# A change to a kernel

A Trainium2 kernel in raw Bass. Each change is traced through the code before it is run; then its result is given, and at the end why.

## The inputs

From the reference program:

~~~python
D_MODEL = 2048
BATCH = 1
SEQ = 256
DEPTH = 1
BLOCK = 128
N_BRANCH = 4
BRANCH_W = D_MODEL // 4
A_HEADS = 4
A_HD = BRANCH_W // (2 * A_HEADS)
B_WIDTH = BRANCH_W
B_BLOCKS = 8
B_CONV = 4
B_C = 8.0
C_HEADS = 4
C_HD = BRANCH_W // C_HEADS
D_HEADS = 8
D_KV = 2
D_GROUP = D_HEADS // D_KV
D_HD = BRANCH_W // D_HEADS
WINDOW = 128
D_FF = -(-8 * D_MODEL // (3 * 256)) * 256
IN_SIZES = (
    2 * A_HEADS * A_HD, 2 * A_HEADS * A_HD, 2 * A_HEADS * A_HD,
    B_WIDTH, B_WIDTH,
    C_HEADS * C_HD, C_HEADS * C_HD, C_HEADS * C_HD, C_HEADS,
    D_HEADS * D_HD, D_KV * D_HD, D_KV * D_HD,
    N_BRANCH * D_MODEL,
)
IN_COLS = sum(IN_SIZES)
RMS_EPS = 1e-6
NEG_INF = -1e30
HEAD_DIM = 128
N_MEM = 256
GRID_W = 64
DIL_PAIRS = ((128, 1), (512, 4), (2048, 16))
A_HEADS_PER_GROUP = 2
A_HEADS_2 = A_HEADS_PER_GROUP * len(DIL_PAIRS)
A_BLOCK = 64
B_Q_HEADS = 6
B_KV_HEADS = 2
B_QBLOCK = 128
ROPE_THETA = 10000.0
N_BRANCH_2 = 3
REL_BUCKETS = 32
REL_MAX_DIST = 1024
def setup_inputs(seed=0):
    out = dict(first_inputs(seed))
    for name, value in second_inputs(seed + 1).items():
        if name != "x":
            out[name + "_2"] = value
    return out
def setup_inputs(seed=0):
    import zlib
    import numpy as np
    out = dict(_drawn_inputs(seed))
    spreads = {}
    factors = {'b_gate': 8.0,
     'diff_lk1': 3.684,
     'diff_lq2': 3.863,
     'diff_subln': 5.655,
     'lru_ba': 8.0,
     'lru_bx': 8.0,
     'swa_sinks': 8.0,
     'norm_ffn': 3.802,
     'g_mix_2': 5.373,
     'g_qa_2': 8.0,
     'g_ka_2': 8.0,
     'g_qb_2': 8.0,
     'g_kb_2': 8.0,
     'g_mem_2': 8.0,
     'g_qc_2': 8.0,
     'g_kc_2': 8.0,
     'g_ffn_2': 8.0}
    for name, (base, spread) in spreads.items():
        noise = np.random.default_rng([zlib.crc32(name.encode()), seed]).standard_normal(out[name].shape)
        drawn = base * np.exp(spread * noise) if base else spread * noise
        out[name] = jnp.asarray(drawn.astype(out[name].dtype))
    for name, factor in factors.items():
        out[name] = (out[name] * factor).astype(out[name].dtype)
    return out
~~~

## The kernel

This version passes the check below. Parts that the changes do not touch are left out, as marked.

~~~python
import math
from contextlib import ExitStack
import numpy as np
import concourse.bass as bass
from concourse import mybir
F32 = mybir.dt.float32
F32R = mybir.dt.float32r
BF16 = mybir.dt.bfloat16
ALU = mybir.AluOpType
ACT = mybir.ActivationFunctionType
AX = mybir.AxisListType.X
P = 128
SEQ = 256
D = 2048
KT = D // P
BW = 512
NB = D // BW
# ... lines 18 to 21 left out
RAW_SLOTS, PART_SLOTS = 3, 4
# ... lines 23 to 26 left out
KB = 1024
class Line:
    def __init__(self, sem):
        self.sem, self.count, self.queue, self.seen = sem, 0, [], {}
    def wait(self, *tickets):
        for sem, value in tickets:
            if self.seen.get(sem.name, 0) < value:
                self.seen[sem.name] = value
                self.queue.append(lambda e, s=sem, v=value: e.wait_ge(s, v))
    def run(self, instruction):
        self.queue.append(instruction)
    def do(self, instruction):
        self.count += 1
        self.queue.append(lambda e: instruction(e).then_inc(self.sem, 1))
        return (self.sem, self.count)
# ... lines 42 to 44 left out
class Slot:
    def __init__(self, view):
        self.view, self._users, self.held = view, [], False
    @property
    def users(self):
        return self._users
    @users.setter
    def users(self, tickets):
        self._users, self.held = tickets, False
# ... lines 54 to 78 left out
def build(nc, dram, out):
    ctx = ExitStack()
    with ctx:
        sem_of = {n: ctx.enter_context(nc.semaphore(f"done_{n}")) for n in ("pe", "act", "dve", "pool")}
        pe, act, dve, pool = (Line(sem_of[n]) for n in ("pe", "act", "dve", "pool"))
        sp = Line(None)
        raw_landed = [ctx.enter_context(nc.semaphore(f"raw_landed{i}")) for i in range(RAW_SLOTS)]
        def load(line, to, of, sem_name=None, count=[0]):
            count[0] += 1
            sem = ctx.enter_context(nc.semaphore(sem_name or f"load{count[0]}"))
            line.run(lambda e: e.dma_start(to, of).then_inc(sem, 16))
            return (sem, 16)
        class Port:
            def __init__(self, line, name):
                self.line, self.n = line, 0
                self.sem = ctx.enter_context(nc.semaphore(name))
            def move(self, to, of):
                if self.n:
                    self.line.wait((self.sem, 16 * self.n))
                self.n += 1
                self.line.run(lambda e: e.dma_start(to, of).then_inc(self.sem, 16))
                return (self.sem, 16 * self.n)
# ... lines 101 to 104 left out
        def place(name, shape, dtype, offset):
            return nc.alloc_sbuf_tensor_at(name, [P, *shape], dtype, offset=offset)
        X_AT, RAW_AT = region(16 * KB), region(RAW_SLOTS * 8 * KB)
        HI_AT, LO_AT = region(PART_SLOTS * 4 * KB), region(PART_SLOTS * 4 * KB)
        U_AT, R_AT, Q_AT = region(32 * KB), region(48 * KB), region(48 * KB)
        resid = place("resid", [2, D], F32, X_AT)
# ... lines 111 to 113 left out
        class Split:
# ... lines 115 to 118 left out
            def wrote(self, tiles, tickets, parts=1):
                for k in tiles:
                    self.ready.setdefault(k, []).append(tickets)
# ... lines 122 to 128 stand in the diff
                return self.parts if k in self.ready else 1
        def small(name, shape, dtype=F32):
            size = int(np.prod(shape)) * (4 if dtype != BF16 else 2)
            return place(name, shape, dtype, region((size + 31) // 32 * 32))
        ident = small("ident", [P])
        diag_mask = small("diag_mask", [P])
        ones = small("ones", [SEQ])
        junk = small("junk", [BW], BF16)
        gains = small("gains", [6, KT])
        lru_cols = small("lru_cols", [8, 4])
        stats = small("stats", [192])
        tab1_at = region(3 * KB)
# ... lines 141 to 147 left out
        onehot4 = small("onehot4", [4])
        sink_rows = small("sink_rows", [8])
# ... lines 150 to 157 stand in the diff
                turn[kind] += 1
            slot = slots[turn[kind] % len(slots)]
            turn[kind] += 1
            pe.wait(*slot.users)
            slot.held = True
            return slot
        def matmul(o, w, x, start=True, stop=True):
            pe.run(lambda e: e.matmul(o, w, x, start=start, stop=stop, skip_group_check=True))
        def matmul_done(o, w, x, start=True, stop=True):
            return pe.do(lambda e: e.matmul(o, w, x, start=start, stop=stop, skip_group_check=True))
# ... lines 168 to 172 left out
        def tt(line, o, a, b, op):
            return line.do(lambda e: e.tensor_tensor(o, a, b, op))
        def ts(line, o, a, s1, op0, s2=None, op1=None):
            if op1 is None:
                return line.do(lambda e: e.tensor_scalar(o, a, s1, None, op0))
            return line.do(lambda e: e.tensor_scalar(o, a, s1, s2, op0, op1))
        def stt(o, a, s, b, op0, op1):
            return dve.do(lambda e: e.scalar_tensor_tensor(o, a, s, b, op0, op1))
        def activate(o, a, func, **kw):
            return act.do(lambda e: e.activation(o, a, func, **kw))
        def scaled(o, a, scale):
            return activate(o, a, ACT.Copy, scale=scale)
# ... lines 185 to 196 left out
        def columns(n):
            used_stats[0] += n
            assert used_stats[0] <= 192
            return stats[:, used_stats[0] - n:used_stats[0]]
        junk_written = []
        def square_sum(a, o, ready=()):
            act.wait(*ready, *junk_written)
            junk_written[:] = [activate(junk[:, 0:a.shape[1]], a, ACT.Square, accum_out=o)]
            return junk_written[0]
        def inverse_root(o, squares, n, ready):
            pool.wait(*ready)
# ... lines 208 to 213 stand in the diff
        fill_ones = pool.do(lambda e: e.memset(ones[:, :], 1.0))
        fill_half = pool.do(lambda e: e.memset(minus_half[:, :], -0.5))
        pool.wait(fill_half)
        one_row = pool.do(lambda e: e.memset(table[32:33, :], 1.0))
        pool.wait(one_row)
# ... lines 219 to 232 left out
        def load_next_chunk():
            c = stream["loaded"]
            if c >= len(chunks):
                return
            name, b, k, n, cols = chunks[c]
            slot = c % RAW_SLOTS
            if c >= RAW_SLOTS:
                sp.wait(*last_split[c - RAW_SLOTS])
            raw_loads[slot] += 1
            raw_ticket[c] = (raw_landed[slot], 16 * raw_loads[slot])
            to, of = raw[:, slot, 0:n * cols], dram[name][b, :, k * cols:(k + n) * cols]
            sp.run(lambda e: e.dma_start(to, of).then_inc(raw_landed[slot], 16))
            stream["loaded"] += 1
        def split_next_half():
# ... lines 247 to 258 left out
            if h + 1 == len(halves) or halves[h + 1][0] != c:
                last_split[c] = [t_hi, t_lo]
                load_next_chunk()
            stream["split"] += 1
# ... lines 263 to 277 stand in the diff
            assert (want, kb) == (name, b), (want, kb, name, b)
            stream["block"] += 1
            slot = take("acc", acc)
            v = slot.view
            for j in range(kn // HALF_KT):
# ... lines 283 to 286 left out
                for i in range(HALF_KT):
                    kt = HALF_KT * j + i
                    first, last = kt == 0, kt == kn - 1
                    pe.wait(*left.tickets(kt))
# ... lines 291 to 316 left out
        def put_tile_block(left, src, j, t, gain, ready):
            bank = take("misc", misc)
            pe.wait(*ready, ident_ready)
            done = turn_tiles(bank.view, [src[:, i * P:(i + 1) * P] for i in range(4)])
            o = slice(t * P, (t + 1) * P)
            if gain is None:
                pieces = [(left.hi[:, 4 * j:4 * j + 4, o], left.lo[:, 4 * j:4 * j + 4, o],
                           bank.view[:, :].rearrange("p (a b) -> p a b", a=4), None)]
            else:
                pieces = [(left.hi[:, k, o], left.lo[:, k, o], bank.view[:, (k - 4 * j) * P:(k - 4 * j + 1) * P],
                           gain[:, k:k + 1]) for k in range(4 * j, 4 * j + 4)]
                act.wait(gains_ready)
                dve.wait(gains_ready)
# ... lines 330 to 340 stand in the diff
                     ("head_gain_cols", head_gain_cols[:, :]), ("fox_bias", fox_bias[0:4, :]),
# ... lines 342 to 360 stand in the diff
        dqT, cqT, ckT = spot("dqT", 12, [4, SEQ]), spot("cqT", 16, [4, SEQ]), spot("ckT", 20, [4, SEQ])
        cv, dkT, cfT = spot("cv", 24, [2, BW]), spot("dkT", 28, [SEQ]), spot("cfT", 29, [SEQ])
        dv = spot("dv", 30, [2, P])
        lxT, lgT = spot("lxT", 32, [4, SEQ]), spot("lgT", 36, [4, SEQ])
        y_lru = Split("y_lru", 4, Q_AT + 24 * KB)
        y_diff = Split("y_diff", 4, Q_AT + 32 * KB)
        y_win = Split("y_win", 4, Q_AT + 40 * KB)
# ... lines 368 to 381 stand in the diff
        got_lg = keep(1, lgT)
        def log1p(o, e, s, s2, ready):
            dve.wait(*ready)
            t = ts(dve, s2, e, 2.0, ALU.add)
# ... lines 386 to 393 left out
            for k in (15, 13, 11, 9, 7, 5, 3):
                dve.wait(t)
                t = stt(o, o, 1.0 / k, s2, ALU.add, ALU.mult)
            dve.wait(t)
            t = stt(o, o, 1.0, s, ALU.add, ALU.mult)
# ... lines 399 to 412 stand in the diff
            soft, e, s, s2 = columns(4), columns(4), columns(4), columns(4)
            neg = columns(4)
            t = ts(dve, neg, lru_cols[:, 7, :], -1.0, ALU.mult)
# ... lines 416 to 488 left out
            dve.wait(root, ix)
# ... lines 490 to 501 left out
            t = stt(work[:, :, :], work[:, :, :], 0.5, lgT[:, :, :], ALU.mult, ALU.mult)
            got = split_store([(y_lru.hi[:, :, :], y_lru.lo[:, :, :], work[:, :, :], None)], [t])
# ... lines 504 to 520 stand in the diff
        SPANS = ((0, P), (P, 3 * P))
        def scores(q, k, more=None, ready=()):
            bank = take("misc", misc)
# ... lines 524 to 536 left out
        def exponents(p, src, neg_max, total, ready):
            act.wait(*ready)
            for qt, (a, b) in enumerate(SPANS):
                t = activate(p[:, a:b], src[:, a:b], ACT.Exp, bias=neg_max[:, qt:qt + 1],
                             accum_out=total[:, qt:qt + 1])
# ... lines 542 to 569 left out
        def diff_attention():
            pool.wait(*y_lru.tickets(0))
# ... lines 572 to 575 left out
            dve.wait(ld["subln_col"])
# ... lines 577 to 579 left out
            for h in range(4):
                slope = 2.0 ** (-8.0 * (h + 1) / 4)
                e_done = []
                for m in range(2):
# ... lines 584 to 587 left out
                    dve.wait(done, ld["c_dist_a"], *p.users, lam_ready)
# ... lines 589 to 628 left out
                c = scaled(y.view[:, :, :], o[:, 0:SEQ].rearrange("p (a b) -> p a b", a=2), 1.0)
                bank.users = [c]
                root = inverse_root(ss, ss, P, [t])
                yield
# ... lines 633 to 638 stand in the diff
                y.users = [done]
                act.wait(gain_ready)
                bank.users = split_store([(y_diff.hi[:, h, :], y_diff.lo[:, h, :], bank.view[:, 0:SEQ], sub_gain)],
# ... lines 642 to 644 left out
        def window_attention():
            neg_sink, es = columns(8), columns(4)
            dve.wait(ld["sinks"])
            ns_ready = ts(dve, neg_sink, sink_rows[:, :], -1.0, ALU.mult)
            for j in range(4):
                pTs = []
                for kv in range(2):
# ... lines 652 to 655 left out
                    nm, total = attn_stats[kv][:, 0:2], attn_stats[kv][:, 2:4]
                    bank, done = scores(dqT[rows, j, :], dkT[rows, :], ready=[*got_dq, got_dk])
                    dve.wait(done, ld["c_dist_d"], *p.users)
# ... lines 659 to 667 left out
                    t = tt(dve, total, total, es[:, 2 * kv:2 * kv + 2], ALU.add)
                    dve.wait(t)
                    t = dve.do(lambda e, total=total: e.reciprocal(total, total))
# ... lines 671 to 676 stand in the diff
                    yield
                bank = take("misc", misc)
                pe.wait(*pTs, got_dv)
# ... lines 680 to 689 left out
        def forget_attention():
# ... lines 691 to 694 left out
            dve.wait(got_cf, ld["fox_bias"], *y_diff.tickets(3), fill_ones, ld["c_onehot4"])
# ... lines 696 to 716 left out
            for h in range(4):
                p, pT = prob[h % 2], probT[h % 2]
                nm, total = attn_stats[h % 2][:, 0:2], attn_stats[h % 2][:, 2:4]
# ... lines 720 to 732 left out
                t = dve.do(lambda e, total=total: e.reciprocal(total, total))
# ... lines 734 to 739 stand in the diff
                bank = take("misc", misc)
                pe.wait(t, *got_cv)
                hs = slice(h * P, (h + 1) * P)
# ... lines 743 to 747 left out
                bank.users = split_store([(y_fox.hi[:, h, :], y_fox.lo[:, h, :], bank.view[:, 0:SEQ], None)], [done])
# ... lines 749 to 763 stand in the diff
                for c in range(NB):
                    gate = gate_slots[(n * NB + c) % 2]
                    bias_ready = read_gate.before(n, c, gate)
                    slot, done = stream_block(f"w_gates{suffix}", n * NB + c, left)
# ... lines 768 to 771 left out
                    cs = slice(c * BW, (c + 1) * BW)
# ... lines 773 to 783 left out
        gate_slots = [Slot(spot(f"gate{i}", 4 * i, [2, BW], Q_AT)) for i in range(2)]
        mixed = spot("mixed", 8, [2, D], Q_AT)
# ... lines 786 to 798 stand in the diff
        def mixed_to_left(left, pending):
            def after(c, m):
                def move():
# ... lines 802 to 808 stand in the diff
            mixed, gate_slots, BiasedGates(), mixed_to_left(merged, None))
        def residual_blocks(name, left, scale, squares, nxt, gain, extra=None):
            got = []
            for j in range(NB):
                slot, done = stream_block(name, j, left)
                cs = slice(j * BW, (j + 1) * BW)
# ... lines 815 to 821 left out
                if squares is not None:
                    act.wait(m)
                    for t in range(2):
                        s = square_sum(resid[:, t, cs], squares[:, NB * t + j:NB * t + j + 1])
                    got.append(s)
                    if nxt is not None:
                        def move(j=j, m=m, cs=cs):
# ... lines 829 to 843 stand in the diff
            for part, blocks in enumerate(FF_PARTS):
                hidden = Split(f"hidden_{down_n}{part}", 4 * FF_PARTS[0], R_AT)
                moves = []
                for j in range(blocks):
# ... lines 848 to 864 left out
                    def move(j=j, m=m, sig=sig, hidden=hidden):
                        for t in range(2):
                            put_tile_block(hidden, sig.view[:, t, :], j, t, None, [m])
                            if t:
# ... lines 869 to 875 stand in the diff
                block += blocks
            return ready
        v_left = Split("v", KT, U_AT)
        squares1 = columns(8)
        ready = residual_blocks("w_out", merged, 0.5, squares1, v_left, gains[:, 1, :])
        silu = [Slot(spot(f"silu{i}", 4 * i, [2, BW], Q_AT)) for i in range(2)]
        def ffn_rows(squares, ready):
            r = columns(2)
            half_r, half_r2 = columns(2), columns(2)
            root = row_root(squares, r, ready)
            dve.wait(root)
# ... lines 887 to 895 left out
        after_mix = merged.tickets(KT - 1)
        def memory_in():
            got = []
            for j in range(NB):
                for t in range(2):
                    b = mem_blocks[(2 * j + t) % 2]
                    pool.wait(*b.users, *after_mix)
                    t_in = mem_port[(2 * j + t) % 2].move(b.view[:, :], dram["mem"][t, :, j * BW:(j + 1) * BW])
                    yield
                    yield
                    act.wait(t_in, *after_mix)
                    s = square_sum(b.view[:, :], mem_squares[:, NB * t + j:NB * t + j + 1])
                    put_tile_block(mem_left, b.view, j, t, gains[:, 5, :], [t_in])
                    b.users = [s, *mem_left.ready[4 * j][-1]]
                    got.append(s)
                    yield
            mem_root.append(row_root(mem_squares, r_mem, got))
        mem_root = []
# ... lines 914 to 929 stand in the diff
        root = row_root(squares2, r1, ready)
        def block_norm():
            got = []
            u2_read = [t for k in range(KT) for t in u2.tickets(k)]
            for j in range(NB):
                row = final_row[j % 2]
                pool.wait(*row.users, *[t for k in range(KT) for t in mem_left.tickets(k)])
                r_in = row_port[j % 2].move(
                    row.view[:, :], dram["norm_final"][0:1, j * BW:(j + 1) * BW].partition_broadcast(P))
                dve.wait(r_in, root, *u2_read)
                act.wait(*u2_read)
                cs = slice(j * BW, (j + 1) * BW)
# ... lines 942 to 947 left out
                got.append(s)
                yield
            back = row_root(squares2, r2, got)
            dve.wait(back)
# ... lines 952 to 958 stand in the diff
        stage_m = [Slot(spot(f"stage_m{i}", 44 + 2 * i, [BW], Q_AT)) for i in range(2)]
# ... lines 960 to 969 stand in the diff
        dve.wait(ld["head_gain_cols"])
        q_gain = columns(4)
        q_gain_ready = ts(dve, q_gain, head_gain_cols[:, :], scale128, ALU.mult)
# ... lines 973 to 976 left out
        def head_norms(stages, heads, staged):
            rotary = heads[0][0] in ("qb", "kb")
            for t in range(2):
                st, ss = stages[t], head_ss[t]
                v4 = st.view[:, :].rearrange("p (a b) -> p a b", a=4)
                act.wait(staged[t], *turned.users)
                sq = activate(turned.view[:, :], st.view[:, :], ACT.Square)
                dve.wait(sq)
# ... lines 985 to 987 left out
                root = inverse_root(ss, ss, P, [s])
                yield
                dve.wait(root)
                s = tt(dve, v4, v4, ss.unsqueeze(2).to_broadcast([P, 4, P]), ALU.mult)
                src = st
                if rotary:
# ... lines 994 to 1008 left out
                    dve.wait(s, *turned.users)
# ... lines 1010 to 1015 left out
                    m2 = tt(dve, rope_work[:, :, :], x1, cos, ALU.mult)
                    dve.wait(m1, m2)
# ... lines 1018 to 1024 stand in the diff
                src.users = [done]
                act.wait(done, q_gain_ready, ld["head_gain_cols"])
# ... lines 1027 to 1039 left out
        def project_heads(name, b, left, row_scale, ready, stages, heads):
            slot, done = stream_block(name, b, left)
            if stages[0] in stage_task:
                finish(stage_task[stages[0]])
            act.wait(*ready, done)
            staged = []
            for t in range(2):
                act.wait(*stages[t].users)
# ... lines 1048 to 1054 stand in the diff
            act.wait(*ready, done)
            got = []
            for to, c0, b0, n in spans:
# ... lines 1058 to 1066 left out
        rr = r12_ready
        qc_task = project_heads("w_in2", 0, u2, r12, rr, stage, [("qc", i) for i in range(4)])
        prob2 = [Slot(spot(f"prob2_{i}", 40 + 2 * i, [2, SEQ])) for i in range(2)]
        prob2T = [Slot(spot(f"prob2T_{i}", 44 + 2 * i, [2, SEQ])) for i in range(2)]
        y_cross = Split("y_cross", 4, Q_AT + 36 * KB)
# ... lines 1072 to 1078 stand in the diff
                nm, total = stat2[h % 2][:, 0:2], stat2[h % 2][:, 2:4]
                bank = take("misc", misc)
                pe.wait(*ready())
                for qt in range(2):
                    t = matmul_done(bank.view[:, qt * SEQ:(qt + 1) * SEQ], q[:, h, qt * P:(qt + 1) * P], k[:, kv, :],
                                    start=qt == 0)
                s = bank.view[:, :].rearrange("p (a b) -> p a b", a=2)
                dve.wait(t)
                t = dve.do(lambda e, nm=nm, s=s: e.tensor_reduce(nm, s, AX, ALU.max, negate=True))
                act.wait(t, *p.users)
                for qt in range(2):
                    t = activate(p.view[:, qt, :], s[:, qt, :], ACT.Exp, bias=nm[:, qt:qt + 1],
                                 accum_out=total[:, qt:qt + 1])
                bank.users = [t]
                yield
                dve.wait(t)
                t = dve.do(lambda e, total=total: e.reciprocal(total, total))
# ... lines 1096 to 1101 stand in the diff
                p.users = [done]
                yield
# ... lines 1104 to 1109 stand in the diff
                    done = matmul_done(bank.view[:, 0:SEQ], v[:, st, kv * P:(kv + 1) * P], pT.view[:, st, :],
                                       st == 0, st == 1)
                pT.users = [done]
                yield
# ... lines 1114 to 1166 stand in the diff
                hh, qt = divmod(i, 2)
                p = probd[i % 2]
                pool.wait(*p.users, *table_out)
# ... lines 1170 to 1175 left out
            for i in range(4):
# ... lines 1177 to 1180 left out
                nm, total = stat2[i % 2][:, 0:1], stat2[i % 2][:, 2:3]
# ... lines 1182 to 1196 left out
                dve.wait(t)
                t = dve.do(lambda e, total=total: e.reciprocal(total, total))
# ... lines 1199 to 1204 stand in the diff
                    done = turn_tiles(bank.view, [flat[:, (3 * half + n) * P:(3 * half + n + 1) * P] for n in range(3)])
                    act.wait(done, *pT.users)
                    c = scaled(pT.view[:, :, :, :].rearrange("p a b c -> p (a b c)")[:, 384 * half:384 * (half + 1)],
# ... lines 1208 to 1213 left out
                for n in range(6):
                    g, st = divmod(n, 2)
# ... lines 1216 to 1219 left out
                o = slice(qt * P, (qt + 1) * P)
                bank.users = split_store([(y_dil.hi[:, hh, o], y_dil.lo[:, hh, o], bank.view[:, 0:P], None)], [done])
# ... lines 1222 to 1233 stand in the diff
                return [g]
# ... lines 1235 to 1241 stand in the diff
        mix("2", u2, [(y_cross, 4, cross_task), (y_gqa, 6, gqa_task), (y_dil, 2, dil_task)],
            mixed, gate_slots, ScaledGates(), mixed_to_left(merged2, None))
        v2 = Split("v2", KT, U_AT)
        squares3 = columns(8)
        ready = residual_blocks("w_out2", merged2, 0.5, squares3, v2, gains[:, 4, :])
# ... lines 1247 to 1250 left out
        def store(j, m):
            sp.wait(m)
            cs = slice(j * BW, (j + 1) * BW)
# ... lines 1254 to 1260 stand in the diff
        block = ctx.enter_context(nc.Block())
        block.sync(sp.emit)
# ... lines 1263 to 1285 left out
    onehots = np.zeros((3, 33, 512), np.float32)
# ... lines 1287 to 1290 left out
        onehots[g, 32] = np.where(valid, 0.0, MASKED)
# ... lines 1292 to 1308 left out
    aq, ak, av, bx, bg, cq, ck, cv, cf, dq, dk, dv, gz = (w[:, a:b] for a, b in zip(at[:-1], at[1:]))
# ... lines 1310 to 1341 left out
    qa, ka, va, qb, kb, vb, qc, gz = (w[:, x:y] for x, y in zip(at[:-1], at[1:]))
# ... lines 1343 to 1362 left out
    dram = {n: nc.dram_tensor(f"in_{n}", v.shape, mybir.dt.from_np(v.dtype), kind="ExternalInput").ap()
            for n, v in arrays.items()}
    dram["scratch_bias"] = nc.dram_tensor("scratch_bias", (6, P, BW), F32, kind="Internal").ap()
    out = nc.dram_tensor("out_tokens", (2, P, D), F32, kind="ExternalOutput").ap()
    build(nc, dram, out)
    got = run_bass_kernel_spmd(nc, [{f"in_{n}": v for n, v in arrays.items()}], core_ids=[0])
    return got.results[0]["out_tokens"].reshape(1, SEQ, D)
~~~

## The check

Each version is built for the chip and then run in the instruction-level simulator with its race detector on. The run must end, and the outputs must be finite and agree with the reference within bounds. A version can fail by a data race, a semaphore race, a deadlock, NaN or inf, wrong values, a read of memory that it has not written, or a refusal by the build. The simulator fills memory that was never written with NaN and refuses most reads of bytes that still belong to an earlier tile. The race detector takes semaphore waits and drains, with what follows from them, as order. Queue order serves between TensorE's matmuls and transposes, except in the row-tile case below; on another engine it does not order a compute instruction's write after an earlier compute instruction's read, whatever the distance. It also counts as data races, when nothing orders them, two engines on one PSUM bank and 32-partition quadrant, reads included; two matmuls from different row tiles of one tiling mode into one bank and quadrant; and two Pool instructions in which different Q7 cores both read or both write the same 16 partitions, the cores being counted from each operand's start partition. A wait on an engine's compute instruction covers its earlier compute instructions. Most reads of SBUF or PSUM bytes last written under another tensor's name are refused, padding included.

## Change 1, to the kernel above

~~~diff
--- before.py
+++ after.py
@@ -122,7 +122,7 @@
                     self.parts = parts
             def tickets(self, k):
                 while len(self.ready.get(k, ())) < self.parts_of(k):
-                    assert background, "a left operand that nobody writes"
+                    assert movers or tasks, "a left operand that nobody writes"
                     step_background()
                 return [t for group in self.ready[k] for t in group]
             def parts_of(self, k):
@@ -150,8 +150,8 @@
         table = small("table", [6])
         minus_half = small("minus_half", [16])
         assert at[0] <= nc.sbuf_usable_end, (at[0], nc.sbuf_usable_end)
-        acc = [Slot(ctx.enter_context(nc.psum_tensor(f"acc{i}", [P, 2, BW], F32))) for i in range(3)]
-        misc = [Slot(ctx.enter_context(nc.psum_tensor(f"misc{i}", [P, BW], F32))) for i in range(2)]
+        acc = [Slot(ctx.enter_context(nc.psum_tensor(f"acc{i}", [P, 2, BW], F32))) for i in range(2)]
+        misc = [Slot(ctx.enter_context(nc.psum_tensor(f"misc{i}", [P, BW], F32))) for i in range(4)]
         turn = {"acc": 0, "misc": 0}
         def take(kind, slots):
             while slots[turn[kind] % len(slots)].held:
@@ -208,6 +208,11 @@
             t = ts(pool, o, squares, 1.0 / n, ALU.mult, EPS, ALU.add)
             pool.wait(t)
             return tt(pool, o, o, minus_half[:, 0:o.shape[1]], ALU.pow)
+        def row_root(squares, o, ready):
+            total = columns(2)
+            dve.wait(*ready)
+            t = dve.do(lambda e: e.tensor_reduce(total, squares.rearrange("p (t j) -> p t j", j=NB), AX, ALU.add))
+            return inverse_root(o, total, D, [t])
         const_ready = [load(pool, t[:, :] if len(t.shape) == 2 else t[:, :, :], dram[n], f"ld_{n}")
                        for t, n in ((ident, "c_ident"), (gains, "gains"))]
         ident_ready, gains_ready = const_ready
@@ -263,15 +268,16 @@
         def split_ahead(h):
             while stream["split"] < min(h + AHEAD + 1, len(halves)):
                 split_next_half()
-        background = []
+        movers, tasks = [], []
         def step_background():
-            if background:
-                try:
-                    next(background[0])
-                except StopIteration:
-                    background.pop(0)
+            for lane in (movers, tasks):
+                if lane and not lane[0].gi_running:
+                    try:
+                        next(lane[0])
+                    except StopIteration:
+                        lane.pop(0)
         def finish(task):
-            while task in background:
+            while task in movers or task in tasks:
                 step_background()
         def stream_block(name, b, left, feature_major=0):
             want, kb, k0, kn, cols = plan[stream["block"]]
@@ -330,11 +336,13 @@
             bank.users = split_store(pieces, [done])
             left.wrote(range(4 * j, 4 * j + 4), bank.users, parts=2)
         lhs = Split("u", KT, U_AT)
-        x_ready = []
-        for t in range(2):
-            x_ready.append(load(sp, resid[:, t, :], dram["x"][t], f"ld_x{t}"))
-        for _ in range(RAW_SLOTS):
-            load_next_chunk()
+        x_ready = {}
+        for j in range(NB):
+            for t in range(2):
+                cs = slice(j * BW, (j + 1) * BW)
+                x_ready[t, j] = load(sp, resid[:, t, cs], dram["x"][t, :, cs], f"ld_x{t}_{j}")
+            if j < RAW_SLOTS:
+                load_next_chunk()
         ld = {}
         for n, v in (("c_diag_mask", diag_mask[:, :]), ("c_dist_a", dist_a[:, :]), ("c_dist_d", dist_d[:, :]),
                      ("lru_cols", lru_cols[:, :, :]), ("subln_col", subln_col[:, :]),
@@ -342,19 +350,34 @@
                      ("c_onehot4", onehot4[0:4, :]), ("table", table[0:32, :])):
             ld[n] = load(pool, v, dram[n], f"ld_{n}")
         ld["sinks"] = load(pool, sink_rows[:, :], dram["sinks"].partition_broadcast(P), "ld_sinks")
-        scaled_x = place("scaled_x", [2, D], F32, Q_AT)
-        squares = columns(2)
-        r_mix = columns(2)
-        for t in range(2):
-            act.wait(x_ready[t])
-            big_junk = place(f"big_junk{t}", [D], F32, R_AT + t * 8 * KB)
-            sq = activate(big_junk[:, :], resid[:, t, :], ACT.Square, accum_out=squares[:, t:t + 1])
-            root = inverse_root(r_mix[:, t:t + 1], squares[:, t:t + 1], D, [sq])
-            for j in range(NB):
-                dve.wait(root, x_ready[t])
-                cs = slice(j * BW, (j + 1) * BW)
-                m = ts(dve, scaled_x[:, t, cs], resid[:, t, cs], r_mix[:, t:t + 1], ALU.mult)
-                put_tile_block(lhs, scaled_x[:, t, cs], j, t, gains[:, 0, :], [m])
+        squares0, r_mix = columns(8), columns(2)
+        diag_r = place("diag_r", [2, P], F32, Q_AT)
+        r_rows = place("r_rows", [SEQ], F32, Q_AT + KB)
+        def first_rows():
+            got = [square_sum(resid[:, t, j * BW:(j + 1) * BW], squares0[:, NB * t + j:NB * t + j + 1], [x_ready[t, j]])
+                   for j in range(NB) for t in range(2)]
+            yield
+            root = row_root(squares0, r_mix, got)
+            dve.wait(root, ident_ready)
+            for t in range(2):
+                m = ts(dve, diag_r[:, t, :], ident[:, :], r_mix[:, t:t + 1], ALU.mult)
+            yield
+            bank = take("misc", misc)
+            pe.wait(m, fill_ones)
+            for t in range(2):
+                done = matmul_done(bank.view[:, t * P:(t + 1) * P], ones[:, 0:P], diag_r[:, t, :], start=t == 0)
+            act.wait(done)
+            bank.users = [scaled(r_rows[:, :], bank.view[:, 0:SEQ], 1.0)]
+            r_ready0.extend([root, *bank.users])
+        r_ready0 = []
+        for j in range(NB):
+            def move(j=j):
+                for t in range(2):
+                    put_tile_block(lhs, resid[:, t, j * BW:(j + 1) * BW], j, t, gains[:, 0, :], [x_ready[t, j]])
+                yield
+            movers.append(move())
+        rows_task = first_rows()
+        movers.append(rows_task)
         def spot(name, kb, shape, base=R_AT, dtype=F32):
             return place(name, shape, dtype, base + int(kb * KB))
         aqT, akT, av = spot("aqT", 0, [4, SEQ]), spot("akT", 4, [4, SEQ]), spot("av", 8, [2, BW])
@@ -368,14 +391,16 @@
         y_fox = Split("y_fox", 4, R_AT + 40 * KB)
         def keep(b, to, feature_major=True, scale=1.0):
             slot, done = stream_block("w_in", b, lhs, feature_major=4 if feature_major else 0)
-            act.wait(done)
+            finish(rows_task)
             got = []
             for i in range(2):
-                o = to[:, 2 * i:2 * i + 2, :] if feature_major else to[:, i, :]
-                a = slot.view[:, i, :]
                 if feature_major:
-                    a = a.rearrange("p (a b) -> p a b", a=2)
-                got.append(scaled(o, a, scale))
+                    dve.wait(done, *r_ready0)
+                    got.append(stt(to[:, 2 * i:2 * i + 2, :], slot.view[:, i, :].rearrange("p (a b) -> p a b", a=2),
+                                   scale, r_rows[:, :].unsqueeze(1).to_broadcast([P, 2, SEQ]), ALU.mult, ALU.mult))
+                else:
+                    act.wait(done, *r_ready0)
+                    got.append(scaled(to[:, i, :], slot.view[:, i, :], r_mix[:, i:i + 1]))
             slot.users = got
             return got
         got_lx = keep(0, lxT)
@@ -399,14 +424,13 @@
             dve.wait(t)
             return ts(dve, o, o, 2.0, ALU.mult)
         def lru():
-            xc, gate_w = spot("xc", 0, [4, SEQ], Q_AT), spot("lru_gate_w", 4, [8, P], Q_AT)
+            xc, gate_w = spot("xc", 0, [4, SEQ], Q_AT + 24 * KB), spot("lru_gate_w", 4, [8, P], Q_AT)
             decay, drive = spot("decay", 8, [4, SEQ], Q_AT), spot("drive", 12, [4, SEQ], Q_AT)
             work = spot("lru_work", 16, [4, SEQ], Q_AT)
             work2 = spot("lru_work2", 20, [4, SEQ], Q_AT)
-            pool.wait(*lhs.tickets(KT - 1))
             w_ready = load(pool, gate_w[:, :, :], dram["lru_gate_w"], "ld_lru_gate_w")
             cols_ready = ld["lru_cols"]
-            dve.wait(*got_lx, *got_lg, cols_ready, *lhs.tickets(KT - 1))
+            dve.wait(*got_lx, *got_lg, cols_ready)
             act.wait(*got_lx, cols_ready)
             half_bias = columns(8)
             hb = [ts(dve, half_bias[:, 4 * g:4 * g + 4], lru_cols[:, 5 + g, :], 0.5, ALU.mult) for g in range(2)]
@@ -504,17 +528,18 @@
             y_lru.wrote(range(4), got)
             yield
         lru_task = lru()
-        background.append(lru_task)
+        tasks.append(lru_task)
         got_aq = keep(2, aqT, scale=64 ** -0.5)
         got_ak = keep(3, akT)
         got_av = keep(4, av, feature_major=False)
         slot, done = stream_block("w_in_misc", 0, lhs, feature_major=2)
-        act.wait(done)
-        got_dk = scaled(dkT[:, :], slot.view[:, 0, 0:SEQ], 1.0)
-        got_cf = scaled(cfT[:, :], slot.view[:, 0, SEQ:2 * SEQ], 1.0)
-        got_dv = scaled(dv[:, :, :], slot.view[:, 1, 0:SEQ].rearrange("p (a b) -> p a b", a=2), 1.0)
-        slot.users = [got_dv]
-        finish(lru_task)
+        dve.wait(done, *r_ready0)
+        act.wait(done, *r_ready0)
+        got_dk = tt(dve, dkT[:, :], slot.view[:, 0, 0:SEQ], r_rows[:, :], ALU.mult)
+        got_cf = tt(dve, cfT[:, :], slot.view[:, 0, SEQ:2 * SEQ], r_rows[:, :], ALU.mult)
+        for t in range(2):
+            got_dv = scaled(dv[:, t, :], slot.view[:, 1, t * P:(t + 1) * P], r_mix[:, t:t + 1])
+        slot.users = [got_cf, got_dv]
         prob = [Slot(spot(f"prob{i}", 32 + 1.5 * i, [384])) for i in range(2)]
         probT = [Slot(spot(f"probT{i}", 35 + 1.5 * i, [384])) for i in range(2)]
         y_tok = [Slot(spot(f"y_tok{i}", 38 + i, [2, P])) for i in range(2)]
@@ -633,6 +658,7 @@
                 dve.wait(root, c)
                 for qt in range(2):
                     pools = t = ts(dve, y.view[:, qt, :], y.view[:, qt, :], ss[:, qt:qt + 1], ALU.mult)
+                yield
                 bank = take("misc", misc)
                 pe.wait(t)
                 done = turn_tiles(bank.view, [y.view[:, 0, :], y.view[:, 1, :]])
@@ -671,6 +697,7 @@
                     dve.wait(t)
                     for qt, (a, b) in enumerate(SPANS):
                         t = ts(dve, p.view[:, a:b], p.view[:, a:b], total[:, qt:qt + 1], ALU.mult)
+                    yield
                     t, read = turn_probs(p.view, pT, [t])
                     p.users = [read]
                     pTs.append(t)
@@ -734,6 +761,7 @@
                 dve.wait(t)
                 for qt, (a, b) in enumerate(SPANS):
                     t = ts(dve, p.view[:, a:b], p.view[:, a:b], total[:, qt:qt + 1], ALU.mult)
+                yield
                 t, read = turn_probs(p.view, pT, [t])
                 p.users = [read]
                 yield
@@ -749,15 +777,15 @@
                 y_fox.wrote([h], bank.users)
                 yield
         diff_task = diff_attention()
-        background.append(diff_task)
+        tasks.append(diff_task)
         got_dq = keep(5, dqT, scale=64 ** -0.5)
         win_task = window_attention()
-        background.append(win_task)
+        tasks.append(win_task)
         got_cq = keep(6, cqT, scale=128 ** -0.5)
         got_ck = keep(7, ckT)
         got_cv = keep(8, cv, feature_major=False)
         fox_task = forget_attention()
-        background.append(fox_task)
+        tasks.append(fox_task)
         def mix(suffix, left, branches, mixed, gate_slots, read_gate, after):
             last = {}
             for n, (y, tiles, task) in enumerate(branches):
@@ -786,13 +814,14 @@
         bias_port = Port(pool, "bias_landed")
         class BiasedGates:
             def before(self, n, c, gate):
-                pool.wait(*gate.users, *y_lru.tickets(0))
+                pool.wait(*gate.users, *y_lru.tickets(0), *got_ck, got_cf)
                 row = dram["b_gate"][0:1, (n * NB + c) * BW:(n * NB + c + 1) * BW]
                 return bias_port.move(gate.view[:, 0, :], row.partition_broadcast(P))
             def evacuate(self, slot, done, gate, bias_ready):
                 dve.wait(done, bias_ready)
                 for t in (1, 0):
-                    s = tt(dve, gate.view[:, t, :], slot.view[:, t, :], gate.view[:, 0, :], ALU.add)
+                    s = stt(gate.view[:, t, :], slot.view[:, t, :], r_mix[:, t:t + 1], gate.view[:, 0, :],
+                            ALU.mult, ALU.add)
                 slot.users = [s]
                 act.wait(s)
                 return [activate(gate.view[:, :, :], gate.view[:, :, :], ACT.Tanh, scale=0.5)]
@@ -802,7 +831,7 @@
                     for t in range(2):
                         put_tile_block(left, mixed[:, t, c * BW:(c + 1) * BW], c, t, None, [m])
                         yield
-                background.append(move())
+                movers.append(move())
             return after
         merged = Split("m", KT, R_AT)
         mix("", lhs, [(y_lru, 4, lru_task), (y_diff, 4, diff_task), (y_win, 4, win_task), (y_fox, 4, fox_task)],
@@ -829,15 +858,10 @@
                             for t in range(2):
                                 put_tile_block(nxt, resid[:, t, cs], j, t, gain, [m])
                                 yield
-                        background.append(move())
+                        movers.append(move())
                 if extra:
                     extra(j, m)
             return got
-        def row_root(squares, o, ready):
-            total = columns(2)
-            dve.wait(*ready)
-            t = dve.do(lambda e: e.tensor_reduce(total, squares.rearrange("p (t j) -> p t j", j=NB), AX, ALU.add))
-            return inverse_root(o, total, D, [t])
         def ffn(names, left, half_r, half_r2, r_ready, squares, nxt, gain, extra=None):
             gate_n, up_n, down_n = names
             block = 0
@@ -869,7 +893,7 @@
                                 sig.users = hidden.ready[4 * j][-1]
                             yield
                     moves.append(move())
-                    background.insert(0, moves[-1])
+                    movers.append(moves[-1])
                 last = part == len(FF_PARTS) - 1
                 ready = residual_blocks(down_n, hidden, 1.0, squares if last else None,
                                         nxt, gain, extra if last else None)
@@ -914,16 +938,41 @@
         gain12 = columns(16)
         dve.wait(gains_ready)
         gain12_ready = tt(dve, gain12, gains[:, 2, :], gains[:, 3, :], ALU.mult)
-        mem_task = memory_in()
+        toeplitz = dram["scratch_bias"]
+        onehots, rows_out = spot("onehots", 44, [BW], Q_AT), spot("bias_rows", 46, [BW], Q_AT)
+        spread = place("table_spread", [6, P], F32, tab1_at)
+        onehot_port, store_port = Port(pool, "onehots_landed"), Port(pool, "bias_rows_stored")
+        table_out, spread_read = [], []
+        def bias_table():
+            dve.wait(one_row, ld["table"], *y_diff.tickets(3), *y_win.tickets(3))
+            wide = dve.do(lambda e: e.tensor_copy(spread[0:33, :, :],
+                                                  table[0:33, :].unsqueeze(2).to_broadcast([33, 6, P])))
+            done = None
+            for h in range(6):
+                if h % 2 == 0:
+                    pool.wait(*([done] if done else after_mix))
+                    t = onehot_port.move(onehots[0:33, :], dram["c_onehots"][h // 2])
+                    yield
+                    yield
+                bank = take("misc", misc)
+                pe.wait(t, wide)
+                done = matmul_done(bank.view[:, :], spread[0:33, h, :], onehots[0:33, :])
+                act.wait(done, *after_mix, *table_out[-1:])
+                c = scaled(rows_out[:, :], bank.view[:, :], 1.0)
+                bank.users = [c]
+                pool.wait(c)
+                table_out.append(store_port.move(toeplitz[h], rows_out[:, :]))
+                yield
+                yield
+            spread_read.append(done)
+        mem_task, table_task = memory_in(), bias_table()
         u2 = Split("u2", KT, U_AT)
         act.wait(gain12_ready)
         squares2 = columns(8)
-        background.append(mem_task)
+        tasks.extend([mem_task, table_task])
         ready = ffn(("w_ffn_gate", "w_ffn_up", "w_ffn_down"), v_left, half_r, half_r2, r_ready,
                     squares2, u2, gain12)
-        finish(mem_task)
-        while background:
-            step_background()
+        finish(table_task)
         r1, r2, r12 = columns(2), columns(2), columns(2)
         final_row = [Slot(spot(f"final_row{i}", 40 + 2 * i, [BW], Q_AT)) for i in range(2)]
         row_port = [Port(pool, f"final_row_landed{i}") for i in range(2)]
@@ -952,7 +1001,7 @@
             r12_ready.append(tt(dve, r12, r1, r2, ALU.mult))
         r12_ready = []
         norm_task = block_norm()
-        background.append(norm_task)
+        movers.append(norm_task)
         qaT, kaT, va = spot("qaT", 0, [6, SEQ]), spot("kaT", 6, [6, SEQ]), spot("va", 12, [2, 6 * P])
         qbT, kbT, vb = spot("qbT", 18, [6, SEQ]), spot("kbT", 24, [2, SEQ]), spot("vb", 26, [2, 2 * P])
         qcT, kcT, vc = spot("qcT", 28, [4, SEQ]), spot("kcT", 32, [4, SEQ]), spot("vc", 36, [2, BW])
@@ -960,10 +1009,12 @@
         stage = [Slot(spot(f"stage{i}", 2 * i, [BW], Q_AT)) for i in range(2)]
         turned = Slot(spot("turned", 4, [BW], Q_AT))
         rope_work = spot("rope_work", 6, [4, 64], Q_AT)
-        pool.wait(*y_diff.tickets(3), *y_win.tickets(3))
+        pool.wait(*spread_read)
         tab_ready = [load(pool, rope[:, :, :, :], dram["c_rope"], "ld_rope"),
                      load(pool, head_gain_rows[:, :, :].rearrange("p a b -> p (a b)"),
                           dram["head_gain_rows"].partition_broadcast(P), "ld_head_gain_rows")]
+        for st in stage_m:
+            st.users = [table_out[-1], *spread_read]
         head_ss = [columns(4), columns(4)]
         gain_col = {}
         scale128 = 128 ** -0.5
@@ -1018,7 +1069,7 @@
                     s = tt(dve, outs[:, :, :, 1], outs[:, :, :, 1], rope_work[:, :, :], ALU.add)
                     st.users = [s]
                     src = turned
-                    yield
+                yield
                 bank = take("misc", misc)
                 pe.wait(s)
                 done = turn_tiles(bank.view, [src.view[:, i * P:(i + 1) * P] for i in range(4)])
@@ -1048,7 +1099,7 @@
                 staged.append(scaled(stages[t].view[:, :], slot.view[:, t, :], row_scale[:, t:t + 1]))
             slot.users = staged
             task = stage_task[stages[0]] = head_norms(stages, heads, staged)
-            background.insert(0, task)
+            movers.append(task)
             return task
         def project_values(name, b, left, row_scale, ready, spans):
             slot, done = stream_block(name, b, left)
@@ -1072,7 +1123,9 @@
         y_gqa = Split("y_gqa", 6, Q_AT + 24 * KB)
         y_dil = Split("y_dil", 2, Q_AT + 44 * KB)
         stat2 = [columns(4), columns(4)]
-        def dense_attention(n_heads, q, k, v, group, y, ready):
+        def dense_attention(n_heads, q, k, v, group, y, norms, ready):
+            while norms in movers:
+                yield
             for h in range(n_heads):
                 kv = h // group
                 p, pT = prob2[h % 2], prob2T[h % 2]
@@ -1096,6 +1149,7 @@
                 dve.wait(t)
                 for qt in range(2):
                     t = ts(dve, p.view[:, qt, :], p.view[:, qt, :], total[:, qt:qt + 1], ALU.mult)
+                yield
                 bank = take("misc", misc)
                 pe.wait(t)
                 done = turn_tiles(bank.view, [p.view[:, qt, st * P:(st + 1) * P] for st in range(2) for qt in range(2)])
@@ -1104,6 +1158,7 @@
                 act.wait(done, *pT.users)
                 t = scaled(pT.view[:, :, :], bank.view[:, :].rearrange("p (a b) -> p a b", a=2), 1.0)
                 bank.users = [t]
+                yield
                 bank = take("misc", misc)
                 pe.wait(t)
                 for st in range(2):
@@ -1114,53 +1169,25 @@
                 bank.users = split_store([(y.hi[:, h, :], y.lo[:, h, :], bank.view[:, 0:SEQ], None)], [done])
                 y.wrote([h], bank.users)
                 yield
-        cross_task = dense_attention(4, qcT, kcT, vc, 1, y_cross,
+        cross_task = dense_attention(4, qcT, kcT, vc, 1, y_cross, qc_task,
                                      lambda: [*head_ready["qc"], *head_ready["kc"], *got_vc])
-        background.append(cross_task)
+        tasks.append(cross_task)
         project_heads("w_in2", 1, u2, r12, rr, stage, [("qb", j) for j in range(4)])
-        project_heads("w_in2", 2, u2, r12, rr, stage, [("qb", 4), ("qb", 5), ("kb", 0), ("kb", 1)])
+        kb_task = project_heads("w_in2", 2, u2, r12, rr, stage, [("qb", 4), ("qb", 5), ("kb", 0), ("kb", 1)])
         got_vb = project_values("w_in2", 3, u2, r12, rr, [(vb, 0, 0, 2 * P), (va, 0, 2 * P, 2 * P)])
-        gqa_task = dense_attention(6, qbT, kbT, vb, 3, y_gqa,
+        gqa_task = dense_attention(6, qbT, kbT, vb, 3, y_gqa, kb_task,
                                    lambda: [*head_ready["qb"], *head_ready["kb"], *got_vb])
-        background.append(gqa_task)
+        tasks.append(gqa_task)
         got_va = got_vb + project_values("w_in2", 4, u2, r12, rr, [(va, 2 * P, 0, BW)])
         heads_a = [("qa", i) for i in range(6)] + [("ka", i) for i in range(6)]
         for g in range(3):
             a_task = project_heads("w_in2", 5 + g, u2, r12, rr, stage, heads_a[4 * g:4 * g + 4])
-        finish(a_task)
-        toeplitz = dram["scratch_bias"]
-        onehots = spot("onehots", 0, [BW], Q_AT)
-        rows_out = spot("bias_rows", 2, [BW], Q_AT)
-        spread = spot("table_spread", 4, [6, P], Q_AT)
-        def bias_table():
-            users = [*stage[0].users, *stage[1].users, *turned.users]
-            dve.wait(one_row, ld["table"], *users)
-            wide = dve.do(lambda e: e.tensor_copy(spread[0:33, :, :],
-                                                  table[0:33, :].unsqueeze(2).to_broadcast([33, 6, P])))
-            stores, done = [], wide
-            for h in range(6):
-                if h % 2 == 0:
-                    pool.wait(*users, done)
-                    t = onehot_port.move(onehots[0:33, :], dram["c_onehots"][h // 2])
-                bank = take("misc", misc)
-                pe.wait(t, wide)
-                done = matmul_done(bank.view[:, :], spread[0:33, h, :], onehots[0:33, :])
-                act.wait(done, *users, *stores)
-                c = scaled(rows_out[:, :], bank.view[:, :], 1.0)
-                bank.users = [c]
-                pool.wait(c)
-                stores = [store_port.move(toeplitz[h], rows_out[:, :])]
-                yield
-            table_out.extend(stores)
-        onehot_port, store_port = Port(pool, "onehots_landed"), Port(pool, "bias_rows_stored")
-        table_out = []
-        table_task = bias_table()
-        background.append(table_task)
-        finish(table_task)
         probd = [Slot(spot(f"probd{i}", 28 + 3 * i, [3, SEQ])) for i in range(2)]
         probdT = [Slot(spot(f"probdT{i}", 34 + 3 * i, [3, 2, P])) for i in range(2)]
         skew_port = [Port(pool, f"bias_landed{i}") for i in range(2)]
         def dilated_attention():
+            while a_task in movers:
+                yield
             pool.wait(*y_cross.tickets(3))
             bias_in = {}
             def fetch(i):
@@ -1199,6 +1226,7 @@
                 dve.wait(t)
                 t = ts(dve, flat, flat, total, ALU.mult)
                 yield
+                yield
                 for half in range(2):
                     bank = take("misc", misc)
                     pe.wait(t)
@@ -1222,12 +1250,13 @@
                 y_dil.wrote([hh], bank.users, parts=2)
                 yield
         dil_task = dilated_attention()
-        background.append(dil_task)
+        tasks.append(dil_task)
         class ScaledGates:
             def before(self, n, c, gate):
                 return None
             def evacuate(self, slot, done, gate, _):
-                act.wait(done, *gate.users, half_r12_ready, *gates_free)
+                finish(a_task)
+                act.wait(done, *gate.users, half_r12_ready, *[u for s in (*stage, turned) for u in s.users])
                 for t in range(2):
                     g = activate(gate.view[:, t, :], slot.view[:, t, :], ACT.Tanh, scale=half_r12[:, t:t + 1])
                 slot.users = [g]
@@ -1235,7 +1264,6 @@
         half_r12 = columns(2)
         dve.wait(*r12_ready)
         half_r12_ready = ts(dve, half_r12, r12, 0.5, ALU.mult)
-        gates_free = [*table_out]
         for g in gate_slots:
             g.users = []
         merged2 = Split("m2", KT, R_AT)
@@ -1254,7 +1282,7 @@
             for t in range(2):
                 stored.append(load(sp, out[t, :, cs], resid[:, t, cs], f"stored{j}_{t}"))
         ffn(("w_ffn_gate2", "w_ffn_up2", "w_ffn_down2"), v2, half_r, half_r2, r_ready, None, None, None, store)
-        while background:
+        while movers or tasks:
             step_background()
         assert stream["half"] == len(halves)
         sp.wait(*stored)
~~~

### Trace

1. Hunks in order.
- `tickets`: the assert names `movers or tasks`.
- PSUM: `acc` 3→2, `misc` 2→4.
- `row_root` moves up.
- `background` becomes two lanes with a `gi_running` test.
- x is loaded in 8 pieces, one semaphore each.
- `scaled_x` and `big_junk` go; `diag_r` (Q+0..1K), `r_rows` (Q+1..2K) and `first_rows` come.
- `keep` multiplies by r on evacuation.
- `xc` moves to Q+24K; lru waits on `lhs.tickets` go.
- The misc block is scaled by r; `finish(lru_task)` goes.
- Yields are added in the attentions.
- The bias gates use `r_mix`.
- Movers are appended, not inserted first.
- `bias_table` moves into the first FFN, with onehots Q+44K, rows Q+46K and spread at `tab1_at`.
- Rope waits and `stage_m.users` change; `dense_attention` and `dilated_attention` spin on their norms; `ScaledGates` waits on stage users.

2. PSUM space. `acc` is 2 × 4 KiB = 4 banks and `misc` is 4 × 2 KiB = 4 banks, 8 in all, which is exactly what the Trainium skill gives per partition. `take` skips held slots. Main code holds an acc slot until it sets `slot.users`; two in the FFN (gate and up) would still fit. No printed generator takes acc.

3. Can the scheduler spin for ever at build? A head that is running is skipped and the other lane still moves, so nesting is at most two deep. Only the frame that called `next` pops, and nothing is inserted at index 0 any more. Diff needs `y_lru.tickets(0)`, and lru stands before it in `tasks`. Fox needs y_diff, also earlier. `block_norm` needs u2, whose moves stand before it in `movers`, and mem_left, complete because `finish(table_task)` implies mem_task was popped. The spins `while norms in movers: yield` return control, and each step also advances movers. It ends. Every ticket waited on was already emitted, so a cycle among instructions cannot form.

4. First rows. Movers are move(0..3), then `rows_task`. `stream_block("w_in", 0)` calls `tickets(0)`; the step emits both transposes of j=0, each after `x_ready[t, 0]`. By kt=12 move(3) has run. The last step of that `stream_block` emits eight `square_sum`s into columns NB*t+j, the same layout `row_root` rearranges. `dve.wait(root, ident_ready)` precedes the two `diag_r` writes, and `pe.wait(m, fill_ones)` covers both by the later one. ones.T @ diag_r puts r of each token on all partitions. The second matmul has start=False at fresh columns: the first cleared the bank's bits, so it overwrites. `r_rows` takes 256 columns after `act.wait(done)`.

5. Is the algebra intact? u is now x·gain and r is applied later. Feature-major output has tokens along the free axis, so `r_rows` broadcast over two tiles is right. Token-major output uses `r_mix[:, i:i+1]`. In the misc block dv columns t*P.. belong to token tile t, as the old rearrange had it. The gate gets slot·r + bias, then tanh. The order t=1, t=0 reads the bias in half 0 before overwriting it. Every printed consumer of lhs is scaled.

6. Operands. `scalar_tensor_tensor` on DVE has one PSUM tensor input and one in SBUF; the skill allows at most one from PSUM. `tensor_tensor` for dk and cf is the same. ACT Copy with a column scale is already used in `project_heads`.

7. Bank conflict in the misc block? DVE reads `slot.view[:, 0]`, ACT reads `slot.view[:, 1]`; each is 512 fp32, its own bank. `slot.users = [got_cf, got_dv]`: the later DVE ticket covers dk, the last ACT ticket covers both halves of dv.

8. Changed writers. lx, lg, aq, ak, dq, cq, ck are now written by DVE. `dve.wait(*got_lx, *got_lg, ...)` and `act.wait(*got_lx, ...)` remain. ACT does not wait on got_lg in print; whether it reads lgT directly is in left-out lines. The printed use `stt(work, work, 0.5, lgT...)` is DVE. `scores` waits on got_dq and got_dk through PE, and fox through `dve.wait(got_cf, ...)`.

9. Removed waits on x. DVE once waited on x_ready and later updates resid. Now root follows the DVE reduction, which waits on all eight ACT squares, which wait on all eight loads, so the writes are ordered after the loads. The PE transposes precede the u tickets and all of w_in after block 0.

10. Lru memory. `gate_w` at Q+4..8K formerly overlaid `scaled_x`, so its wait on lhs had a reason; nothing now lives there. `xc` at Q+24..28K overlays `y_lru.hi`. The hi store waits on t, the last DVE op, behind `dve.wait(root, ix)`; DVE reads of xc precede t, and gate matmuls feed root and ix. A PE or pool reader not feeding those would be in left-out lines. y_lru is written whole, so PE reads its own name.

11. r_rows lifetime. Gate slot 0 (Q+0..4K) covers diag_r and r_rows. The bias DMA waits `*y_lru.tickets(0), *got_ck, got_cf`. The order of the blocks that read `r_rows` is 0,1,2,3, misc, 5,6,7; the last DVE reader is ck, whose ticket covers the rest. Slot 1 covers gate_w, freed by y_lru.

12. Without `finish(lru_task)`, prob/probT/y_tok at R+32..40K still overlay lxT and lgT. Main writes only dqT, cqT, ckT, cv at 12..28K; diff is emitted after lru by lane order. Diff begins with waits partly left out, which the diff does not touch.

13. bias_table. `spread` is 6·128·4 = 3072 B, all of `tab1_at`. DVE waits on y_diff and y_win, whose own DVE tickets follow the table reads. h=0: pool waits after_mix, loads onehots; ACT waits after_mix, since Q+44..48K was y_win; store 1. h=1: ACT waits `table_out[-1:]`. h=2: pool waits the h=1 matmul, then reloads. h=5: last store, and `spread_read` gets the last matmul. The port waits for its own earlier transfer, so thresholds 16..96 are unambiguous.

14. Reuse. `pool.wait(*spread_read)` precedes rope, and through `wide` implies the old y_diff/y_win waits. stage_m (44, 46) gets the last store and last matmul; `act.wait(*stages[t].users)` uses them. Dil fetches wait on `*table_out`.

15. Gates of mix 2 at Q+0..8K cover stage, turned and rope_work. `finish(a_task)` runs before the user lists are read. Stage users are PE transposes. rope_work was last touched by DVE for kb, and the later square reads behind the a-heads' transposes are DVE ops after it. Ordered.

16. FIFO movers. Hidden moves write R after their PE transposes, issued after earlier readers of R; the skill says matmuls complete in program order. Merged moves need the last branch's y, hence all attentions. Silu users are set in the same order as slots.

17. Stats columns grow by 8 (squares 2→8, total 2) against 192. Printed requests sum near 160, but several are left out, so the total cannot be formed. Semaphores grow by six.

18. Weighing. No printed line leads to a failure. The riskiest new access is the gate DMA over `r_rows`, closed by `*got_ck`; next is `xc` under y_lru.hi, closed by the split's wait on t. The residue is the column count and left-out lru lines. The forecast is that it passes.

Verdict before the run: it passes the check (chance of passing: 80 in 100).

### Result

The version passed the check.

## Why change 1 passed

A near version read memory that it had not written, or went out of bounds:

~~~text
RuntimeError: Attempt to read data for sbuf tensor qcT_140 (id: 97) accessed memory that's potentially conflicting with
  - hidden_w_ffn_down1_lo_131 (line 106, 
~~~

From that version to this one:

~~~diff
--- before.py
+++ after.py
@@ -1124,5 +1124,7 @@
         y_dil = Split("y_dil", 2, Q_AT + 44 * KB)
         stat2 = [columns(4), columns(4)]
-        def dense_attention(n_heads, q, k, v, group, y, ready):
+        def dense_attention(n_heads, q, k, v, group, y, norms, ready):
+            while norms in movers:
+                yield
             for h in range(n_heads):
                 kv = h // group
@@ -1168,11 +1170,11 @@
                 y.wrote([h], bank.users)
                 yield
-        cross_task = dense_attention(4, qcT, kcT, vc, 1, y_cross,
+        cross_task = dense_attention(4, qcT, kcT, vc, 1, y_cross, qc_task,
                                      lambda: [*head_ready["qc"], *head_ready["kc"], *got_vc])
         tasks.append(cross_task)
         project_heads("w_in2", 1, u2, r12, rr, stage, [("qb", j) for j in range(4)])
-        project_heads("w_in2", 2, u2, r12, rr, stage, [("qb", 4), ("qb", 5), ("kb", 0), ("kb", 1)])
+        kb_task = project_heads("w_in2", 2, u2, r12, rr, stage, [("qb", 4), ("qb", 5), ("kb", 0), ("kb", 1)])
         got_vb = project_values("w_in2", 3, u2, r12, rr, [(vb, 0, 0, 2 * P), (va, 0, 2 * P, 2 * P)])
-        gqa_task = dense_attention(6, qbT, kbT, vb, 3, y_gqa,
+        gqa_task = dense_attention(6, qbT, kbT, vb, 3, y_gqa, kb_task,
                                    lambda: [*head_ready["qb"], *head_ready["kb"], *got_vb])
         tasks.append(gqa_task)
~~~

The change splits one background list into `movers` and `tasks`, and `step_background` now advances the head of both. Before, `background.insert(0, task)` put head norms ahead of the attention. Now `cross_task` can advance beside `qc_task`, which fills qcT. `pe.wait(*ready())` does not repair that: the lambda reads `head_ready["qc"]` when the instruction is emitted, so tickets not yet recorded add no wait.

The line that holds it is `while norms in movers: yield` at the head of `dense_attention`, with `qc_task` and `kb_task` passed in. A norm task leaves `movers` only once it is exhausted, and that lane is first in, first out, so earlier norms are finished too. `dilated_attention` has `while a_task in movers` for the same reason.

The near version lacks the loop and both arguments. Its message reports a read of `qcT_140` on bytes of `hidden_w_ffn_down1_lo_131`, the second FFN part's left operand, which shares the R region. Likely the reader is the score matmul `q[:, h, ...]`, emitted before the norm's write; the printed text names the tensors, not the instruction. The deciding rule, that most reads of bytes last written under another tensor's name are refused, is the check's. The need to emit the writer first comes from the code.

On a chip. No chip run of this version is shown, and a pass in the simulator leaves that open.

The trace in hindsight. The forecast was right, but the trace did not isolate the decisive risk. Step 3 looked at `while norms in movers: yield` only as a possible endless spin and never asked what it protects; step 18 ranked the gate DMA over `r_rows` and `xc` as the riskiest. Step 17 is false at "Printed requests sum near 160": the printed calls, with the totals inside `row_root`, give 134, or 142 if `ffn_rows` runs a second time in left-out lines. Its growth of 8 columns and six semaphores is right. The pass settles the 192-column doubt and, for this simulated run, the left-out lru reads in steps 8 and 10. Steps 4, 8, 10, 12 and 17 leaned on left-out lines.

To carry over. When one ordered work list becomes two lanes advanced together, check every consumer whose ticket list is read at emission: its producer in the other lane must already have recorded those tickets, by a line that ensures it.
